# A change to a kernel

A Trainium2 kernel in Tile. Each change is traced through the code before it is run; then its result is given, and at the end why.

## The inputs

From the reference program:

~~~python
D_MODEL = 1024
BATCH = 1
SEQ = 512
DEPTH = 2
GRID_W = 64
CTX_LEN = 256
N_BRANCH = 4
BRANCH_W = 512
RW_HEADS = 8
RW_HEAD = 64
RW_C = RW_HEADS * RW_HEAD
RW_DECAY_LORA = 64
RW_ICLR_LORA = 64
RW_GN_EPS = 64e-5
RW_SHIFT_W = 3 * RW_C + RW_DECAY_LORA + RW_ICLR_LORA
CONV_CH = 512
CONV_K = 31
CONV_LN_EPS = 1e-5
WA_HEADS = 8
WA_KV_HEADS = 2
WA_HEAD = 64
WA_GROUP = WA_HEADS // WA_KV_HEADS
WINDOW = 128
BLOCK = 128
WA_SCALE = WA_HEAD ** -0.5
MLA_HEADS = 8
MLA_Q_RANK = 256
MLA_KV_RANK = 128
MLA_NOPE = 64
MLA_ROPE = 32
MLA_V = 64
MLA_SCALE = (MLA_NOPE + MLA_ROPE) ** -0.5
ROPE_BASE = 10000.0
NORM_EPS = 1e-6
IN_SPLITS = (
    ("rw", RW_SHIFT_W),
    ("cv_glu", 2 * CONV_CH),
    ("wa_q", WA_HEADS * WA_HEAD),
    ("wa_k", WA_KV_HEADS * WA_HEAD),
    ("wa_v", WA_KV_HEADS * WA_HEAD),
    ("mla_dq", MLA_Q_RANK),
    ("mla_dkv", MLA_KV_RANK),
    ("mla_kr", MLA_ROPE),
    ("z", N_BRANCH * BRANCH_W),
    ("gate", N_BRANCH * D_MODEL),
)
~~~

The reference program's inputs, by name, type and shape:

~~~text
x: float32 [1, 512, 1024]
c: float32 [1, 1024]
ctx: float32 [1, 256, 1024]
c_ctx: float32 [1024]
norm_w: float32 [2, 1024]
ada_w: float32 [2, 1024, 3072]
ada_b: float32 [2, 3072]
w_in: float32 [2, 1024, 10016]
rwkv_mu: float32 [2, 1664]
rwkv_w0: float32 [2, 2, 512]
rwkv_w_up: float32 [2, 2, 64, 512]
rwkv_a0: float32 [2, 2, 512]
rwkv_a_up: float32 [2, 2, 64, 512]
rwkv_k_k: float32 [2, 512]
rwkv_k_a: float32 [2, 512]
rwkv_r_k: float32 [2, 8, 64]
rwkv_gn_w: float32 [2, 512]
rwkv_gn_b: float32 [2, 512]
conv_w: float32 [2, 31, 512]
conv_b: float32 [2, 512]
conv_ln_w: float32 [2, 512]
conv_ln_b: float32 [2, 512]
attn_sink: float32 [2, 8]
mla_q_norm: float32 [2, 256]
mla_q_up: float32 [2, 256, 768]
mla_kv_norm: float32 [2, 128]
mla_kv_up: float32 [2, 128, 1024]
w_branch: float32 [2, 4, 512, 1024]
w_out: float32 [2, 1024, 1024]
final_norm_w: float32 [1024]
~~~

## The kernel

This version passes the check below. Parts that the changes do not touch are left out, as marked.

~~~python
import math
from contextlib import ExitStack
import numpy as np
import concourse.bass as bass
import concourse.tile as tile
from concourse import mybir
F32 = mybir.dt.float32
F32R = mybir.dt.float32r
BF16 = mybir.dt.bfloat16
AF = mybir.ActivationFunctionType
ALU = mybir.AluOpType
AX = mybir.AxisListType
PSUM = bass.MemoryType.PSUM
DRAM = bass.MemoryType.DRAM
D = 1024
KT = 8
TC, TX = 256, 512
TT_ = TC + TX
NL = 2
SEG_C, SEG_X = (0, TC), (TC, TT_)
C0 = math.exp(-0.5)
NCH = TT_ // 64
NCC = TC // 64
GT, GC, NG = 256, 4, 3
HALVES = [32 * h + 16 * m + j for m in range(2) for h in range(2) for j in range(16)]
TILES = {}
# ... lines 27 to 29 left out
        TILES[name] = len(cols)
# ... lines 31 to 37 left out
    glu = 1664
# ... lines 39 to 51 left out
    kr = dq + 384
# ... lines 53 to 69 left out
PAR = {}
# ... lines 71 to 93 left out
    add("mask", np.tile(np.concatenate([strict, incl], 1), (2, 1)))
# ... lines 95 to 123 left out
def pack(inp):
# ... lines 125 to 163 left out
    par[:, :, o:o + n] = A["final_norm_w"].reshape(8, 128).T[None]
    out["par"] = par
# ... lines 166 to 171 stand in the diff
        self.taps = taps or {}
        self.uid = 0
        nc = self.nc
        self.cp = es.enter_context(tc.tile_pool(name="const", bufs=1))
        self.hp = es.enter_context(tc.tile_pool(name="hx", bufs=KT))
        self.wp = es.enter_context(tc.tile_pool(name="w", bufs=2))
        self.ps = es.enter_context(tc.tile_pool(name="ps", bufs=1, space=PSUM))
        self.dr = es.enter_context(tc.tile_pool(name="dr", bufs=1, space=DRAM))
        self.cst = self.cp.tile([128, NCONST], F32, name="cst")
        nc.sync.dma_start(self.cst, a["cst"])
    def n(self, s):
        self.uid += 1
        return f"{s}_{self.uid}"
# ... lines 185 to 187 left out
    def pm(self, name, i=0, n=1):
        o, _ = PAR[name]
        return self.par[:, o + i:o + i + n]
    def pd(self, n=512):
        return self.ps.tile([128, n], F32, tag="d", name=self.n("d"), bufs=2)
    def pD(self, n):
        return self.psum("D", [128, 512], 4)[:, :n]
    def psum(self, tag, shape, bufs):
        return self.pp.tile(shape, F32, tag=tag, name=self.n(tag), bufs=bufs)
    def pA(self, shape):
        return self.psum("A", shape, 3)
# ... lines 199 to 209 left out
    def split_w(self, src, n=1024, pool=None, bufs=3, raws=None):
        nc, tc = self.nc, self.tc
        pool = pool or self.wp
        out = []
        for o in range(0, n, 512):
            raw = (raws or self.wp).tile([128, 512], F32, tag="raw", name=self.n("raw"), bufs=3)
            hi = pool.tile([128, 512], F32R, tag="wh", name=self.n("wh"), bufs=bufs)
            lo = pool.tile([128, 512], F32R, tag="wl", name=self.n("wl"), bufs=bufs)
            with tc.high_priority(PRIO[self.urgent]):
                nc.sync.dma_start(raw, src[:, o:o + 512])
                nc.scalar.copy(hi, raw)
# ... lines 221 to 232 stand in the diff
            ps = (psum or self.pd)(s1 - s0)
            outs.append(ps)
# ... lines 235 to 246 stand in the diff
        ws = [self.split_w(self.a["w_in"][l, TILES[nm]], pool=pool, bufs=6, raws=pool if l else None) for nm in names]
        self.urgent = 0
        for seg in (SEG_C, SEG_X):
            for nm, w in zip(names, ws):
                psum = None if seg == SEG_X and nm != "wa" else self.pD
                self.begun[nm, (seg,)] = self.dense(w, self.hx, (seg,), psum)
# ... lines 253 to 263 left out
    def ada(self, pool, bufs, psum, l, fts, mod, par):
        nc = self.nc
        m = min(2, len(fts))
        for g in range(0, len(fts), m):
            bank = psum([128, 130 * m])
# ... lines 269 to 278 left out
            o, _ = PAR["adab"]
# ... lines 280 to 284 left out
    def ada_later(self, pool, mods):
# ... lines 286 to 288 left out
        def load(i):
            raws.append(pool.tile([128, 512], F32, tag="araw", name=self.n("ada"), bufs=ARAW))
# ... lines 291 to 323 left out
        d = self.cp.tile([128, 64], F32, tag="dpar", name=self.n("dpar"), bufs=1)
        self.dp = {}
# ... lines 326 to 347 left out
        s0, s1 = (SEG_C, SEG_X)[j]
# ... lines 349 to 374 left out
    def rwkv(self, l, rp):
        nc = self.nc
        self.last = l == NL - 1
        self.low_engine = nc.gpsimd
        both = (SEG_C, SEG_X)
        early = (("f", TX + 2, FB), ("stg", TX, STG), ("cu", TX + 30, 1), ("cacc", TX, 1))
        for tag, n, bufs in (("KB", 1024, 4), ("KR", 1024, 4), ("v2", 512, 4), ("KBt", 512, 2), ("VU", 512, 2),
                             ("X0", 256, 2), ("Xc", 128, 2), ("M", 128, 3), ("MD", 128, 2), ("o0", 256, 1),
                             ("o1", 512, 1), ("gsq", 256, 1), ("gb", 256, 1)) + (early if l else ()) + (("G", 1024, 7),):
            rp.tile([128, n], F32, tag=tag, name=self.n(tag), bufs=bufs)
        self.TM = rp.tile([128, 2 * NCH, 64], F32, tag="TM", name=self.n("TM"), bufs=1)
        right = ExitStack()
        self.rq = rq = right.enter_context(self.tc.tile_pool(name=f"q{l}", bufs=1, side="right", reuse_waits="tile"))
        for tag, n, bufs in (("wup", 512, 1), ("wul", 512, 1), ("r", GT, RB), ("tmp", GT, 4), ("kk", GT, 1),
                             ("th", GT, 1), ("kd", GT, 2), ("big", 1024, 3)):
            rq.tile([128, n], F32, tag=tag, name=self.n(tag), bufs=bufs)
        wa = self.dr.tile([2, 128, TT_], F32, name=self.n("wa"))
        self.rkv = {}
        def lora(segs):
            for ps, (s0, s1) in zip(self.proj(l, "wa", segs), segs):
                both = rp.tile([128, 2, TX], F32, tag="KB", name=self.n("wab"), bufs=4)
# ... lines 396 to 398 left out
                nc.scalar.copy(hi.bitcast(F32R), x)
                nc.vector.tensor_tensor(out=x.bitcast(F32R), in0=x, in1=hi, op=ALU.subtract)
                nc.scalar.dma_start(wa[0, 0:64, s0:s1], hi[0:64])
                nc.scalar.dma_start(wa[0, 64:128, s0:s1], x[0:64])
# ... lines 403 to 411 stand in the diff
        if not self.last:
            self.rwkv_proj(l, rp, 0, "r", both)
        else:
            self.rwkv_proj(l, rp, 0, "r", (SEG_X,))
# ... lines 416 to 461 stand in the diff
    def stage(self, rp, n):
# ... lines 463 to 469 stand in the diff
            raw = self.rq.tile([128, 256], F32, tag="tmp", name=self.n("wraw"), bufs=4)
            hi, lo = (st[w][:, x].rearrange("p d c -> p (d c)") for w in ("wup", "wul"))
            nc.sync.dma_start(raw, self.a["w_up"][l, p][:, 256 * x:256 * x + 256])
            nc.scalar.copy(hi, raw)
            nc.vector.tensor_tensor(out=lo, in0=raw, in1=hi.bitcast(F32), op=ALU.subtract)
        st["Dl"] = rp.tile([128, 2, NCH], F32, tag="Dl", name=self.n("Dl"), bufs=2)
        st["bon"] = self.dr.tile([128, TT_], F32, tag="bon", name=self.n("bon"), bufs=2)
        return st
    def rwkv_prep(self, rp, g, wa, st):
        nc = self.nc
        p = st["p"]
        s0, s1 = GT * g, GT * g + GT
        n = GT
        readout = not (self.last and g == 0)
        for x in ((0,) if g == 0 else (1, 2) if g == 1 else ()):
            st["KB"][x] = rp.tile([128, 2, GC, 2, 64], F32, tag="KB", name=self.n("KB"), bufs=4)
            st["KR"][x] = rp.tile([128, GC, 2, 2, 64], F32, tag="KR", name=self.n("KR"), bufs=4)
            st["v2"][x] = rp.tile([128, GC, 2, 64], F32, tag="v2", name=self.n("v2"), bufs=4)
        dest = (g, (0, 2, 1)[g])
        ch = lambda ap: ap.rearrange("p (c t) -> p c t", t=64)
        T = lambda nm, tag="tmp", bufs=4: self.rq.tile([128, GT], F32, tag=tag, name=self.n(nm), bufs=bufs)
        V, S, P = nc.vector, nc.scalar, nc.gpsimd
# ... lines 492 to 495 left out
        k, v, xl, r = big[:, 0], big[:, 1], big[:, 2:4], T("r", "r", RB)
# ... lines 497 to 501 left out
        def lora(ps, x, d):
            nc.tensor.matmul(ps, lhsT=st["wup"][:, x, d], rhs=xl[:, x].bitcast(F32R), start=True, stop=False)
            nc.tensor.matmul(ps, lhsT=st["wul"][:, x, d], rhs=xl[:, x].bitcast(F32R), start=False, stop=True)
        nc.gpsimd.tensor_copy(st["v2"][dest[0]][:, :, 1, :], ch(v))
        S.copy(st["v2"][dest[1]][:, :, 0, :], ch(v)[:, ::-1, ::-1])
        sq = T("sq")
# ... lines 508 to 513 stand in the diff
        V.scalar_tensor_tensor(out=kk, in0=k, scalar=col("kk", p), in1=kk, op0=ALU.mult, op1=ALU.mult)
        kds = []
        for d in range(2):
            rv = (lambda ap: ap) if d == 0 else (lambda ap: ap[:, ::-1])
            KB, KR, c0 = st["KB"][dest[d]], st["KR"][dest[d]], GC * dest[d]
# ... lines 519 to 524 stand in the diff
            S.activation(kd, th, AF.Identity, bias=dcol("ka1", p), scale=dcol("kah", p))
            nc.vector.tensor_tensor(out=kd, in0=kd, in1=k, op=ALU.mult)
            kds.append(kd)
# ... lines 528 to 533 stand in the diff
            L = T("L")
            V.tensor_tensor_scan(out=L, data0=self.c("scan"), data1=lw, initial=0.0, op0=ALU.mult, op1=ALU.add)
            E = self.rq.tile([128, GC, 65], F32, tag="E", name=self.n("E"), bufs=1)
# ... lines 537 to 546 left out
            V.tensor_tensor(out=KB[:, d, :, xk, :], in0=ch(rv(kd)), in1=ch(en), op=ALU.mult)
            V.scalar_tensor_tensor(out=KB[:, d, :, xb, :], in0=ch(rv(th)), scalar=0.5, in1=ch(en),
                                   op0=ALU.mult, op1=ALU.mult)
        if readout:
            nc.vector.tensor_tensor(out=kds[0], in0=kds[0], in1=kds[1], op=ALU.add)
# ... lines 552 to 583 stand in the diff
        Gs = st["G"]
        nb = 2 * NCH
        T = lambda nm: self.rq.tile([128, 32, 32], F32, tag="big", name=self.n(nm), bufs=3)
        AT, B, X = T("AT"), T("B"), T("X")
        P.memset(AT[:, :, nb:32], 0.0)
        for x, G in enumerate(Gs):
            for d in range(2):
                for h in range(2):
                    b = slice(64 * d + 32 * h, 64 * d + 32 * h + 32)
# ... lines 593 to 599 stand in the diff
        for t in range(31, 0, -1):
            w = 32 - t
            tv = tmp[:, :t * w].rearrange("p (s c) -> p s c", c=w)
            V.tensor_tensor(out=tv, in0=B[:, t, 0:t].unsqueeze(2).to_broadcast([128, t, w]),
                            in1=X[:, t:t + 1, t:32].to_broadcast([128, t, w]), op=ALU.mult)
# ... lines 605 to 620 stand in the diff
                    a, b = slice(64 * d, 64 * d + 32), slice(64 * d + 32, 64 * d + 64)
                    nc.tensor.matmul(ps[b, q - q0, :], lhsT=Gq[q // 4][a, q % 4, d, 32:64], rhs=TA[a, q, :],
                                     start=True, stop=True)
# ... lines 624 to 629 stand in the diff
                    a, b = slice(64 * d, 64 * d + 32), slice(64 * d + 32, 64 * d + 64)
                    nc.tensor.matmul(ps[a, q - q0, :], lhsT=Y[b, q, :], rhs=U[b, q, :], start=True, stop=True)
            pss.append((q0, q1, ps))
        for d in range(2):
            b = slice(64 * d + 32, 64 * d + 64)
            if st["p"] == 0:
                P.tensor_scalar(out=TM[b, :, 0:32], in0=U[b, 0:nb, :], scalar1=0.0, scalar2=None, op0=ALU.mult)
            for h in range(2):
                b = slice(64 * d + 32 * h, 64 * d + 32 * h + 32)
                S.copy(TM[b, :, 32 * h:32 * h + 32], U[b, 0:nb, :])
# ... lines 640 to 649 stand in the diff
        half = (slice(0, 64), slice(64, 128))
        ident = self.c("ident")
        g, cl = c // GC, c % GC
        KB, v2, G = st["KB"][g], st["v2"][g], st["G"][c // 2]
        T = lambda nm, shape, bufs=2: rp.tile(shape, F32, tag=nm, name=self.n(nm), bufs=bufs)
        psa = self.pA([128, 2, 2, 128])
        psb = self.pA([128, 2, 2, 2, 64])
        for i in range(2):
            for d in range(2):
                nc.tensor.transpose(psa[:, i, d], KB[:, d, cl + i].rearrange("p a b -> p (a b)"), ident)
        for i in range(2):
            nc.tensor.transpose(psb[:, 0, i].rearrange("p a b -> p (a b)"),
                                v2[:, cl + i].rearrange("p a b -> p (a b)"), ident)
        KBt = T("KBt", [128, 2, 2, 2, 64])
        VU = T("VU", [128, 2, 2, 2, 64])
        X0 = T("X0", [128, 2, 2, 64])
        S.copy(KBt.rearrange("p i d j n -> p (i d j n)"), psa.rearrange("p i d n -> p (i d n)"))
# ... lines 667 to 672 stand in the diff
                    h = half[1 - d]
# ... lines 674 to 685 stand in the diff
        for i in range(2):
            M = st["M"]
            Ms.append(M)
# ... lines 689 to 695 stand in the diff
                    for d in range(2):
# ... lines 697 to 748 stand in the diff
        for g in range(1 if self.last else 0, NG):
            n = GT
            s0, s1 = GT * g, GT * g + GT
            b = 0 if g == 0 else s0 - TC
            x = st["o"][min(g, 1)][:, b:b + n]
            two = g == NG - 1
            bv = rp.tile([128, n], F32, tag="X0" if two else "gb", name=self.n("bl"), bufs=2 if two else 1)
# ... lines 756 to 766 stand in the diff
            V.tensor_tensor(out=x, in0=x, in1=sq, op=ALU.mult)
            S.activation(x, x, AF.Identity, bias=self.pm("gnb", p), scale=self.pm("gnw", p))
            V.tensor_tensor(out=x, in0=x, in1=bv, op=ALU.add)
            nc.sync.dma_start(self.y[0][:, p, s0:s1], x)
    def side_units(self, l, rp):
        nc = self.nc
        V, S = nc.vector, nc.scalar
        both = (SEG_C, SEG_X)
        full = both if l < NL - 1 else (SEG_X,)
        self.sp, self.cv = {}, self.dr.tile([128, 4, TT_], F32, name=self.n("cv"))
        def store(name, t, s0, s1):
            if name not in self.sp:
# ... lines 779 to 818 stand in the diff
                nc.gpsimd.memset(u[:, 0:15], 0.0)
                nc.gpsimd.memset(u[:, 15 + n:30 + n], 0.0)
                nc.sync.dma_start(u[:, 15:15 + n], self.sp[f"u{i}"][:, s0:s1])
# ... lines 822 to 833 stand in the diff
        wide = lambda ap: ap.unsqueeze(1).to_broadcast([128, 4, CN])
        for s0 in range(TC if l == NL - 1 else 0, TT_, CN)[::-1]:
# ... lines 836 to 860 left out
    def softmax(self, ap, rows, scale, sink=None):
        nc = self.nc
        V, S = nc.vector, nc.scalar
        n = len(rows)
        st = ap.tile([128, 6, 4], F32, tag="st", name=self.n("st"), bufs=3)
        m, nm, tot, e = st[:, 0], st[:, 1], st[:, 2], st[:, 3]
# ... lines 867 to 880 left out
        for i, (_, P) in enumerate(rows):
# ... lines 882 to 890 left out
        nk, nb = P.shape[1:3]
        with self.tc.manual_schedule(engines={mybir.EngineType.PE}):
# ... lines 893 to 905 left out
    def window_inputs(self, l):
        nc = self.nc
        self.wr = ExitStack()
        self.wq = ap = self.wr.enter_context(self.tc.tile_pool(name=f"wq{l}", bufs=1, side="right", reuse_waits="tile"))
        self.rt = ap.tile([128, 2 * TX + 256], F32, tag="rope", name=self.n("rope"), bufs=1)
        nc.sync.dma_start(self.rt[:, :2 * TX], self.a["rope"][:, :2 * TX])
        nc.sync.dma_start(self.rt[:, 2 * TX:], self.a["rope"][:, 3 * TX:])
        self.ak = ap.tile([128, TT_], F32, tag="ak", name=self.n("ak"), bufs=1)
        nc.sync.dma_start(self.ak, self.sp["ak"])
        self.aq = self.window_queries(TC, TT_)
        self.av = ap.tile([128, TT_], F32, tag="av", name=self.n("av"), bufs=1)
        nc.sync.dma_start(self.av, self.sp["av"])
        wide = ap.tile([128, 2 * TT_], F32, tag="akh", name=self.n("qr"), bufs=1)
        self.partners = [self.rotated("ak")] + [self.rotated(f"q{i}", wide[:, TX * i:TX * i + TX]) for i in range(3)]
# ... lines 920 to 930 left out
    def window_rope(self):
        nc = self.nc
        rt = self.rt
        cos, sin = rt[:, 0:TX], rt[:, TX:2 * TX]
        self.mk = mk = self.wq.tile([128, 3, 128], BF16, tag="wmask", name=self.n("wmask"), bufs=1)
        nc.vector.tensor_copy(mk[:, 0:2], rt[:, 2 * TX:].rearrange("p (a b) -> p a b", a=2))
        nc.vector.tensor_copy(mk[:, 2], self.c("ident"))
        for i, x in enumerate([self.ak[:, TC:]] + [self.aq[:, j] for j in range(4)]):
            t = self.partners[i] if i < 4 else self.rotated("q3")
            nc.vector.tensor_tensor(out=t, in0=t, in1=sin, op=ALU.mult)
            nc.vector.tensor_tensor(out=x, in0=x, in1=cos, op=ALU.mult)
            nc.gpsimd.tensor_tensor(out=x, in0=x, in1=t, op=ALU.add)
            if i == 3:
                self.window_keys()
# ... lines 945 to 951 left out
    def window(self, l, ap, nxt):
        nc = self.nc
        V, S, P_ = nc.vector, nc.scalar, nc.gpsimd
        both = (SEG_C, SEG_X)
        full = both if l < NL - 1 else (SEG_X,)
        ident = self.c("ident")
        k, v, mk = self.ak, self.av, self.mk
        sk8 = self.cp.tile([128, 8], F32, tag="sk8", name=self.n("sk8"), bufs=1)
        V.tensor_scalar(out=sk8, in0=self.pm("sink", 0, 8), scalar1=8.0, scalar2=None, op0=ALU.mult)
# ... lines 961 to 972 left out
        units = 0
# ... lines 974 to 1004 left out
        for seg in full[::-1]:
# ... lines 1006 to 1009 left out
            for b in range(nb):
# ... lines 1011 to 1014 left out
                for kv in range(2):
                    P = ap.tile([128, 5, 4, 128], F32, tag="aP", name=self.n("aP"), bufs=2)[:, :nk]
# ... lines 1017 to 1030 left out
    def hilo(self, pool, src, tag, rows=128, bufs=1):
# ... lines 1032 to 1037 left out
    def mla(self, l, ap):
        nc = self.nc
        V, S, P_ = nc.vector, nc.scalar, nc.gpsimd
        both = (SEG_C, SEG_X)
        full = both if l < NL - 1 else (SEG_X,)
        ident = self.c("ident")
        rp = ap.tile([128, TX], F32, tag="rope", name=self.n("ropem"), bufs=1)
# ... lines 1045 to 1072 left out
        for s0, s1 in both:
# ... lines 1074 to 1079 left out
        wh, wl = weights(self.a["kv_up"][l][:, 512:1024], "mw")
# ... lines 1081 to 1088 left out
        kr = load("kr", TC, TT_, "mqh")
        t = ap.tile([128, TX], F32, tag="mtmp", name=self.n("mt"), bufs=1)
        V.tensor_tensor(out=t[rr], in0=kr[96:128], in1=rp[96:128], op=ALU.mult)
        V.tensor_tensor(out=kr[rr], in0=kr[rr], in1=rp[rr], op=ALU.mult)
        V.tensor_tensor(out=kr[rr], in0=kr[rr], in1=t[rr], op=ALU.add)
        S.copy(Kh[rr, TC:], kr[rr])
        V.tensor_tensor(out=Kl[rr, TC:], in0=kr[rr], in1=Kh[rr, TC:].bitcast(F32), op=ALU.subtract)
        kc = load("kr", 0, TC, "mqh")
        S.copy(Kh[rr, :TC], kc[rr])
        V.tensor_tensor(out=Kl[rr, :TC], in0=kc[rr], in1=Kh[rr, :TC].bitcast(F32), op=ALU.subtract)
# ... lines 1099 to 1107 left out
        for s0, s1 in full[::-1]:
# ... lines 1109 to 1115 left out
            for hp in range(4):
# ... lines 1117 to 1119 left out
                for hh in range(2):
# ... lines 1121 to 1150 left out
                    P = P.rearrange("p k i q -> p (k i q)")[:, :nk * n].rearrange("p (k i q) -> p k i q", i=nb, q=128)
# ... lines 1152 to 1157 left out
    def merge(self, l, mp, gp, order, nmp, nxt):
        nc = self.nc
        V, S, P_ = nc.vector, nc.scalar, nc.gpsimd
        segs = (SEG_C, SEG_X) if l < NL - 1 else (SEG_X,)
        t0, t1 = segs[0][0], segs[-1][1]
# ... lines 1163 to 1197 left out
        last = l == NL - 1
        self.low_engine = nc.vector
        op = es.enter_context(self.tc.tile_pool(name=f"o{l}", bufs=1, reuse_waits="tile"))
        if not last:
            self.pp = nmp.enter_context(self.tc.tile_pool(name=f"ps0{l + 1}", bufs=1, space=PSUM, reuse_waits="tile"))
            self.np = nmp.enter_context(self.tc.tile_pool(name=f"nm{l + 1}", bufs=1, side="right", reuse_waits="tile"))
# ... lines 1204 to 1214 left out
        V.tensor_scalar(out=g, in0=self.mod[:, 16:24, :], scalar1=0.25, scalar2=None, op0=ALU.mult)
# ... lines 1216 to 1218 left out
        steps = [(f, segs) for f in range(4)] + [(f, (h,)) for h in parts for f in range(4, 8)]
        acc = gp.tile([128, TT_], F32, tag="zt", name=self.n("sqs"), bufs=1)
        sums = {h: self.pr.tile([128, h[1] - h[0]], F32, tag=f"R{i}", name=self.n("R"), bufs=1)
                for i, h in enumerate(parts)}
        for f, sg in steps:
# ... lines 1224 to 1267 left out
    def run(self):
# ... lines 1269 to 1271 left out
        xt, held = [], ExitStack()
        xp = held.enter_context(tc.tile_pool(name="x0", bufs=1))
# ... lines 1274 to 1279 left out
        nxt = self.layer_params(0)
# ... lines 1281 to 1288 left out
        acc = xp.tile([128, TT_], F32, name="sqs")
# ... lines 1290 to 1295 left out
        for ps, (s0, s1) in zip(sums, (SEG_C, SEG_X)):
# ... lines 1297 to 1302 left out
        for l in range(NL):
# ... lines 1304 to 1310 left out
            if l == 0:
                nxt = self.layer_params(1)
            held = ExitStack()
            mp = held.enter_context(tc.tile_pool(name=f"m{l}", bufs=1, reuse_waits="tile"))
            with tc.tile_pool(name=f"g{l}", bufs=1, reuse_waits="tile") as gp:
# ... lines 1316 to 1327 left out
            if l < NL - 1:
                x1 = self.dr.tile([KT, 128, TT_], F32, name="x1")
# ... lines 1330 to 1337 left out
ARAW = 2
ASTEP = 1
# ... lines 1340 to 1346 stand in the diff
def kernel(**inputs):
    import concourse.bacc as _bacc
    from concourse.bass_utils import run_bass_kernel_spmd as _run
# ... lines 1350 to 1359 left out
~~~

## The check

Each version is built for the chip and then run in the instruction-level simulator with its race detector on. The run must end, and the outputs must be finite and agree with the reference within bounds. A version can fail by a data race, a semaphore race, a deadlock, NaN or inf, wrong values, a read of memory that it has not written, or a refusal by the build. The simulator fills memory that was never written with NaN and refuses most reads of bytes that still belong to an earlier tile. Tile gives a tile its slot at its first write; tiles of one tag take their slots in the order in which the code first writes them, while other ready work may be reordered; a deadlock over slots is found when the kernel is built. The race detector takes semaphore waits and drains, with what follows from them, as order. Queue order serves between TensorE's matmuls and transposes, except in the row-tile case below; on another engine it does not order a compute instruction's write after an earlier compute instruction's read, whatever the distance. It also counts as data races, when nothing orders them, two engines on one PSUM bank and 32-partition quadrant, reads included; two matmuls from different row tiles of one tiling mode into one bank and quadrant; and two Pool instructions in which different Q7 cores both read or both write the same 16 partitions, the cores being counted from each operand's start partition. A wait on an engine's compute instruction covers its earlier compute instructions. Most reads of SBUF or PSUM bytes last written under another tensor's name are refused, padding included.

## Change 1, to the kernel above

~~~diff
--- before.py
+++ after.py
@@ -166,6 +166,12 @@
     out["cst"] = CONST
     out["rope"] = ROPE
     return {k: np.ascontiguousarray(v) for k, v in out.items()}
+def drain(steps):
+    while True:
+        try:
+            next(steps)
+        except StopIteration as e:
+            return e.value
 class Net:
     def __init__(self, es, tc, a, out, taps=None):
         self.es, self.tc, self.nc, self.a, self.out = es, tc, tc.nc, a, out
@@ -221,12 +227,18 @@
                 self.low_engine.tensor_tensor(out=lo, in0=raw, in1=hi.bitcast(F32), op=ALU.subtract)
             out.append((hi, lo))
         return out
-    def mm3(self, ps, wh, wl, xh, xl, first, last):
+    def passes(self, ps, wh, wl, xh, xl, first, last):
         mm = self.nc.tensor.matmul
+        n = xh.shape[-1]
+        yield n
         mm(ps, lhsT=wh, rhs=xh, start=first, stop=False)
+        yield n
         mm(ps, lhsT=wh, rhs=xl, start=False, stop=False)
+        yield n
         mm(ps, lhsT=wl, rhs=xh, start=False, stop=last)
-    def dense(self, w, xs, segs, psum=None):
+    def mm3(self, *args):
+        drain(self.passes(*args))
+    def dense_steps(self, w, xs, segs, psum=None):
         outs = []
         nk = len(xs)
         for s0, s1 in segs:
@@ -235,12 +247,33 @@
             for h, (wh, wl) in enumerate(w):
                 for i in range(4):
                     k, c = 4 * h + i, slice(128 * i, 128 * i + 128)
-                    self.mm3(ps, wh[:, c], wl[:, c], xs[k][0][:, s0:s1], xs[k][1][:, s0:s1], k == 0, k == nk - 1)
+                    yield from self.passes(ps, wh[:, c], wl[:, c], xs[k][0][:, s0:s1], xs[k][1][:, s0:s1], k == 0, k == nk - 1)
         return outs
-    def proj(self, l, name, segs):
+    def dense(self, *args):
+        return drain(self.dense_steps(*args))
+    def proj_steps(self, l, name, segs):
         if (name, segs) in self.begun:
             return self.begun.pop((name, segs))
-        return self.dense(self.split_w(self.a["w_in"][l, TILES[name]]), self.hx, segs)
+        return (yield from self.dense_steps(self.split_w(self.a["w_in"][l, TILES[name]]), self.hx, segs))
+    def proj(self, *args):
+        return drain(self.proj_steps(*args))
+    def pull(self, columns):
+        self.debt += columns
+        while self.debt > 0 and self.flow:
+            n = next(self.flow[0], None)
+            if n is None:
+                self.flow.pop(0)
+            else:
+                self.debt -= n
+                self.left -= n
+        if not self.flow:
+            self.debt = 0
+    def queue(self, steps, columns, at=None):
+        self.flow.insert(len(self.flow) if at is None else at, steps)
+        self.left += columns
+    def finish(self, steps):
+        while any(x is steps for x in self.flow):
+            self.pull(512)
     def begin(self, l, pool):
         names = ("wa", "k0", "v0")
         self.urgent = BP[l]
@@ -403,9 +436,7 @@
                 nc.scalar.dma_start(wa[1, 0:64, s0:s1], x[64:128])
                 nc.scalar.dma_start(wa[1, 64:128, s0:s1], hi[64:128])
         units = self.side_units(l, rp)
-        def fill(n):
-            for _ in range(min(n, len(units))):
-                units.pop(0)()
+        self.flow, self.debt, self.left, self.last_tap = [], 0, 0, None
         for segs in ((SEG_C,), (SEG_X,)):
             lora(segs)
             self.rwkv_proj(l, rp, 0, "kv", segs)
@@ -416,46 +447,94 @@
         self.urgent = 1
         st = self.rwkv_state(l, rp, 0)
         for g in range(NG):
-            self.rwkv_prep(rp, g, wa, st)
-        self.rwkv_gram(rp, st)
-        self.rwkv_factors(st, *self.rwkv_inverse(rp, st))
+            drain(self.rwkv_prep(rp, g, wa, st))
+        st["G"] = []
+        for c in range(0, NCH, 2):
+            self.rwkv_gram(rp, st, c)
+        diag = self.rwkv_inverse(rp, st)
+        self.rwkv_factors(st, *diag)
         self.rwkv_proj(l, rp, 1)
-        fill(FILL[0])
-        for p in range(4):
-            nxt = None
-            if p < 3:
-                nxt = self.rwkv_state(l, rp, p + 1)
-                self.rwkv_prep(rp, 0, wa, nxt)
-            for c in (0, 2, 4, 6):
-                self.rwkv_chunk(rp, st, c)
-            if nxt:
-                for g in range(1, NG):
-                    self.rwkv_prep(rp, g, wa, nxt)
-            self.rwkv_chunk(rp, st, 8)
-            if nxt:
-                self.rwkv_gram(rp, nxt)
-                diag = self.rwkv_inverse(rp, nxt)
-            self.rwkv_chunk(rp, st, 10)
-            if nxt:
-                self.rwkv_factors(nxt, *diag)
-            if p == 2:
-                right.close()
-                self.window_inputs(l)
-            self.rwkv_post(rp, p, st)
-            if p == 3:
-                self.window_rope()
-            if p < 2:
-                self.rwkv_proj(l, rp, p + 2)
-            fill(FILL[p + 1])
-            st = nxt
-        fill(len(units))
-    def rwkv_proj(self, l, rp, p, names="kvr", segs=(SEG_C, SEG_X)):
+        for steps, _ in units[:FIRST]:
+            drain(steps)
+        self.conv_taps(l, rp, 0, diag[-1])
+        for unit in units[FIRST:]:
+            self.queue(*unit)
+        with self.tc.manual_schedule(engines={mybir.EngineType.PE}):
+            st["front"] = drain(self.chunk_front(rp, st, 0))
+            for p in range(4):
+                st = self.rwkv_pair(l, rp, p, st, wa, right)
+            while self.flow:
+                self.pull(512)
+    def rwkv_pair(self, l, rp, p, st, wa, right):
+        nxt = small = proj = None
+        if p < 3:
+            nxt = self.rwkv_state(l, rp, p + 1)
+            nxt["G"] = []
+            small = self.rwkv_prep(rp, 0, wa, nxt)
+        if p < 2:
+            proj = self.rwkv_proj_steps(l, rp, p + 2)
+            self.queue(proj, 24 * TT_ * 3 - (24 * TC if self.last else 0), min(1, len(self.flow)))
+        gap = max(GAP_MIN, (self.left - (3 - p) * (WAIT + SLACK)) // (42 * (3 - p) + 36))
+        for c in (0, 2, 4, 6):
+            for n, _ in enumerate(self.rwkv_chunk(rp, st, c)):
+                if small and n in (1, 3, 4):
+                    next(small, None)
+                if nxt and c == 6 and n in (1, 4):
+                    self.rwkv_gram(rp, nxt, 2 * (n // 3))
+                self.pull(gap)
+            if small and c == 2:
+                drain(small)
+                small = None
+        small = []
+        if nxt:
+            small = [self.rwkv_prep(rp, g, wa, nxt) for g in range(1, NG)]
+        for _ in self.rwkv_chunk(rp, st, 8):
+            self.pull(gap)
+            for _ in range(2):
+                while small and next(small[0], True):
+                    small.pop(0)
+                if small:
+                    self.pull(gap)
+        for steps in small:
+            drain(steps)
+        diag = None
+        if nxt:
+            for c in range(4, NCH, 2):
+                self.rwkv_gram(rp, nxt, c)
+                self.pull(GRAM_GAP)
+            diag = self.rwkv_inverse(rp, nxt)
+            self.conv_taps(l, rp, p + 1, diag[-1])
+        before = self.left
+        for _ in self.rwkv_chunk(rp, st, 10):
+            self.pull(gap)
+        for _ in self.rwkv_post(rp, p, st):
+            self.pull(POST_GAP)
+        if nxt:
+            nxt["front"] = drain(self.chunk_front(rp, nxt, 0))
+        if p == 3:
+            self.window_rope()
+        if proj:
+            self.finish(proj)
+        if nxt:
+            self.pull(max(0, WAIT - (before - self.left)))
+            self.rwkv_factors(nxt, *diag)
+            self.pull(FACTOR_GAP)
+        if p == 2:
+            for name in ("ak", "av", "q0", "q1", "q2", "q3"):
+                assert name in self.sp, name
+            right.close()
+            self.window_inputs(l)
+        return nxt
+    def rwkv_proj(self, *args):
+        drain(self.rwkv_proj_steps(*args))
+    def rwkv_proj_steps(self, l, rp, p, names="kvr", segs=(SEG_C, SEG_X)):
         nc = self.nc
         for nm in names:
             sg = (SEG_X,) if self.last and nm == "r" else segs
             if (nm, p) not in self.rkv:
                 self.rkv[nm, p] = self.dr.tile([128, TT_], F32, tag=f"{nm}mix", name=self.n(f"{nm}mix"), bufs=4)
-            for ps, (s0, s1) in zip(self.proj(l, f"{nm}{p}", sg), sg):
+            pss = yield from self.proj_steps(l, f"{nm}{p}", sg)
+            for ps, (s0, s1) in zip(pss, sg):
                 t = self.stage(rp, s1 - s0)
                 self.shift_mix(rp, ps, 4 * "rkv".index(nm) + p, t)
                 nc.sync.dma_start(self.rkv[nm, p][:, s0:s1], t)
@@ -463,7 +542,7 @@
         return rp.tile([128, TX], F32, tag="stg", name=self.n("stg"), bufs=STG)[:, :n]
     def rwkv_state(self, l, rp, p):
         nc = self.nc
-        st = {"p": p, "KB": {}, "KR": {}, "v2": {}, "M": None, "o": {}, "c": None}
+        st = {"p": p, "KB": {}, "KR": {}, "v2": {}, "M": None, "o": {}}
         st["wup"] = self.rq.tile([128, 2, 2, 128], F32R, tag="wup", name=self.n("wup"), bufs=1)
         st["wul"] = self.rq.tile([128, 2, 2, 128], F32R, tag="wul", name=self.n("wul"), bufs=1)
         for x in range(2):
@@ -508,6 +587,7 @@
         S.activation(sq, k, AF.Square, scale=col("kk", p))
         ps = self.pE([128, n])
         nc.tensor.matmul(ps, lhsT=self.c("blk"), rhs=sq, start=True, stop=True)
+        yield
         kk = T("kk", "kk", 1)
         V.tensor_scalar(out=kk, in0=ps, scalar1=1e-24, scalar2=None, op0=ALU.max)
         V.reciprocal(kk, kk)
@@ -519,6 +599,7 @@
             dc = 4 * d + p
             ps = self.pE([128, n])
             lora(ps, 1, d)
+            yield
             th = T("th", "th", 1)
             S.activation(th, ps, AF.Tanh, bias=dcol("a0h", dc), scale=0.5)
             kd = T("kd", "kd", 2)
@@ -528,6 +609,7 @@
             V.scalar_tensor_tensor(out=th, in0=th, scalar=1.0, in1=kk, op0=ALU.add, op1=ALU.mult)
             ps = self.pE([128, n])
             lora(ps, 0, d)
+            yield
             lw = T("lw")
             S.activation(rv(lw), ps, AF.Tanh, bias=dcol("w0h", dc), scale=0.5)
             V.tensor_scalar(out=lw, in0=lw, scalar1=-0.5 * C0, scalar2=-0.5 * C0, op0=ALU.mult, op1=ALU.add)
@@ -552,32 +634,31 @@
             V.scalar_tensor_tensor(out=kds[0], in0=r, scalar=col("rk", p), in1=kds[0], op0=ALU.mult, op1=ALU.mult)
             ps = self.pE([128, n])
             nc.tensor.matmul(ps, lhsT=self.c("blk"), rhs=kds[0], start=True, stop=True)
+            yield
             bv = T("bv")
             V.tensor_tensor(out=bv, in0=v, in1=ps, op=ALU.mult)
             nc.sync.dma_start(st["bon"][:, s0:s1], bv)
-    def rwkv_gram(self, rp, st):
+    def rwkv_gram(self, rp, st, c):
         nc = self.nc
         mask = self.c("mask")
-        st["G"] = []
-        for c in range(0, NCH, 2):
-            x, cl = c // GC, c % GC
-            KB, KR = st["KB"][x], st["KR"][x]
-            w = 64 if (self.last and x == 0) else 128
-            G = rp.tile([128, 2, 2, 2, 128], F32, tag="G", name=self.n("G"), bufs=NCH // 2 + 1)
-            st["G"].append(G)
-            pss = [self.pA([128, 2, 2, 128]) for j in range(2)]
-            for i in range(2):
-                for d in range(2):
-                    for j in range(2):
-                        rows = slice(64 * j, 64 * j + 64)
-                        nc.tensor.matmul(pss[j][:, i, d, :w],
-                                         lhsT=KB[rows, d, cl + i].rearrange("p a b -> p (a b)"),
-                                         rhs=KR[rows, cl + i, 0:w // 64, d, :],
-                                         start=True, stop=True)
-            for j, ps in enumerate(pss):
-                nc.vector.tensor_tensor(out=G[:, j, :, :, :w].rearrange("p i d w -> p (i d) w"),
-                                        in0=ps[:, :, :, :w].rearrange("p i d w -> p (i d) w"),
-                                        in1=mask[:, :w].unsqueeze(1).to_broadcast([128, 4, w]), op=ALU.mult)
+        x, cl = c // GC, c % GC
+        KB, KR = st["KB"][x], st["KR"][x]
+        w = 64 if (self.last and x == 0) else 128
+        G = rp.tile([128, 2, 2, 2, 128], F32, tag="G", name=self.n("G"), bufs=NCH // 2 + 1)
+        st["G"].append(G)
+        pss = [self.pA([128, 2, 2, 128]) for j in range(2)]
+        for i in range(2):
+            for d in range(2):
+                for j in range(2):
+                    rows = slice(64 * j, 64 * j + 64)
+                    nc.tensor.matmul(pss[j][:, i, d, :w],
+                                     lhsT=KB[rows, d, cl + i].rearrange("p a b -> p (a b)"),
+                                     rhs=KR[rows, cl + i, 0:w // 64, d, :],
+                                     start=True, stop=True)
+        for j, ps in enumerate(pss):
+            nc.vector.tensor_tensor(out=G[:, j, :, :, :w].rearrange("p i d w -> p (i d) w"),
+                                    in0=ps[:, :, :, :w].rearrange("p i d w -> p (i d) w"),
+                                    in1=mask[:, :w].unsqueeze(1).to_broadcast([128, 4, w]), op=ALU.mult)
     def rwkv_inverse(self, rp, st):
         nc = self.nc
         V, S, P = nc.vector, nc.scalar, nc.gpsimd
@@ -593,7 +674,10 @@
                     S.copy(AT[b, :, 4 * x:4 * x + 4].rearrange("p t q -> p q t"),
                            G.rearrange("p j i d t -> p (j i) d t")[b, :, d, 32 * h:32 * h + 32])
         flat = lambda t: t.rearrange("p a b -> p (a b)")
-        V.transpose(out=flat(B), in_=flat(AT))
+        first = V.transpose(out=flat(B), in_=flat(AT))
+        if self.last_tap is not None:
+            self.tc.add_manual_dep(first.ins, self.last_tap.name, mybir.DependencyInfo(
+                mybir.DependencyClass.NoSync, mybir.DependencyReason.DATA), reason="taps")
         P.memset(X, 0.0)
         P.memset(flat(X)[:, ::33], 1.0)
         tmp = self.rq.tile([128, 256], F32, tag="Xt", name=self.n("Xt"), bufs=1)
@@ -605,16 +689,16 @@
             V.tensor_tensor(out=X[:, 0:t, t:32], in0=X[:, 0:t, t:32], in1=tv, op=ALU.subtract)
         U, TA = T("U"), T("TA")
         V.transpose(out=TA.rearrange("p q s -> p s q"), in_=X)
-        V.transpose(out=U.rearrange("p q t -> p t q"), in_=X.rearrange("p s t -> p t s"))
-        return U, TA
-    def rwkv_factors(self, st, U, TA):
+        last = V.transpose(out=U.rearrange("p q t -> p t q"), in_=X.rearrange("p s t -> p t s"))
+        return U, TA, last.ins
+    def rwkv_factors(self, st, U, TA, _):
         nc = self.nc
         S, P = nc.scalar, nc.gpsimd
         TM, nb = self.TM, 2 * NCH
         Y = self.rq.tile([128, 32, 32], F32, tag="big", name=self.n("Y"), bufs=3)
         Gq = [G.rearrange("p j i d t -> p (j i) d t") for G in st["G"]]
-        pss = []
-        for q0, q1 in ((0, 16), (16, 24)):
+        ranges = ((0, 16), (16, 24))
+        for q0, q1 in ranges:
             ps = self.pA([128, q1 - q0, 32])
             for q in range(q0, q1):
                 for d in range(2):
@@ -624,6 +708,9 @@
             for d in range(2):
                 b = slice(64 * d + 32, 64 * d + 64)
                 S.copy(Y[b, q0:q1, :], ps[b])
+        self.pull(FACTOR_GAP)
+        pss = []
+        for q0, q1 in ranges:
             ps = self.pA([128, q1 - q0, 32])
             for q in range(q0, q1):
                 for d in range(2):
@@ -640,10 +727,6 @@
             a = slice(64 * d, 64 * d + 32)
             for q0, q1, ps in pss:
                 S.mul(TM[a, q0:q1, 32:64], ps[a], -1.0)
-    def rwkv_chunk(self, rp, st, c):
-        cur = st["c"] or self.chunk_front(rp, st, c)
-        st["c"] = self.chunk_front(rp, st, c + 2) if c + 2 < NCH else None
-        self.chunk_back(rp, st, c, *cur)
     def chunk_front(self, rp, st, c):
         nc = self.nc
         V, S, mm = nc.vector, nc.scalar, nc.tensor.matmul
@@ -667,6 +750,7 @@
         for d in range(2):
             h = half[1 - d]
             V.tensor_copy(VU[h, d], psb[h, 0])
+        yield
         for i in range(2):
             for j in range(2):
                 for d in range(2):
@@ -674,12 +758,13 @@
                     mm(psb[half[d], 1, i, j], lhsT=G[h, j, i, d, 0:64], rhs=VU[h, d, i, j], start=True, stop=True)
         S.mul(X0, psb[:, 1], -1.0)
         return KBt, VU, X0
-    def chunk_back(self, rp, st, c, KBt, VU, X0):
-        nc, tc = self.nc, self.tc
+    def rwkv_chunk(self, rp, st, c):
+        nc = self.nc
         V, S, P, mm = nc.vector, nc.scalar, nc.gpsimd, nc.tensor.matmul
         half = (slice(0, 64), slice(64, 128))
         g, cl = c // GC, c % GC
         KR, G, TM, Dl = st["KR"][g], st["G"][c // 2], self.TM, st["Dl"]
+        KBt, VU, X0 = st["front"]
         T = lambda nm, shape, bufs=2: rp.tile(shape, F32, tag=nm, name=self.n(nm), bufs=bufs)
         read = not (self.last and g == 0)
         Ms = []
@@ -689,7 +774,8 @@
             D = Dl[:, :, c + i:c + i + 1]
             bank = self.pB([128, 2, 512])
             z = bank[:, :, 0:64]
-            u, q = (bank[:, x, 64:192].rearrange("p (a b) -> p a b", a=2) for x in range(2))
+            u = [bank[half[d], d, 64:192].rearrange("p (a b) -> p a b", a=2) for d in range(2)]
+            q = bank[:, 1, 192:320].rearrange("p (a b) -> p a b", a=2)
             X = X0[:, i]
             if M is not None:
                 for j in range(2):
@@ -697,52 +783,60 @@
                         mm(z[half[d], j], lhsT=KR[half[j], cl + i, 0, d, :], rhs=M[half[j], d], start=True, stop=True)
                 X = T("Xc", [128, 2, 64])
                 V.tensor_tensor(out=X, in0=X0[:, i], in1=z, op=ALU.subtract)
+                yield
             for j in range(2):
                 for d in range(2):
                     h = half[d]
-                    mm(u[h, j], lhsT=TM[h, 2 * c + 2 * j + i, :], rhs=X[h, j], start=True, stop=True)
-            S.copy(VU[half[0], 0, i], u[half[0]])
-            V.tensor_copy(VU[half[1], 1, i], u[half[1]])
-            if c + i == NCH - 1:
-                break
-            for d in range(2):
-                for j in range(2):
-                    mm(q[half[j], d], lhsT=KBt[:, i, d, j], rhs=VU[:, d, i, j], start=True, stop=True)
-            st["M"] = M2 = T("M", [128, 2, 64], 3)
-            if M is None:
-                V.tensor_tensor(out=M2, in0=q, in1=D.to_broadcast([128, 2, 64]), op=ALU.mult)
-                continue
-            MD = T("MD", [128, 2, 64])
-            nc.gpsimd.tensor_tensor(out=MD, in0=M, in1=D.to_broadcast([128, 2, 64]), op=ALU.mult)
-            for d in range(2):
-                V.scalar_tensor_tensor(out=M2[:, d], in0=q[:, d], scalar=D[:, d], in1=MD[:, d],
-                                       op0=ALU.mult, op1=ALU.add)
-        if not read:
-            return
-        po = self.pA([128, 2, 2, 64])
-        with tc.manual_schedule(engines={mybir.EngineType.PE}):
+                    mm(u[d][:, j], lhsT=TM[h, 2 * c + 2 * j + i, :], rhs=X[h, j], start=True, stop=True)
+            S.copy(VU[half[0], 0, i], u[0])
+            V.tensor_copy(VU[half[1], 1, i], u[1])
+            if i == 0 and c + 2 < NCH:
+                front = self.chunk_front(rp, st, c + 2)
+                next(front)
+            elif c + 2 < NCH:
+                st["front"] = drain(front)
+            yield
+            if c + i < NCH - 1:
+                for d in range(2):
+                    for j in range(2):
+                        mm(q[half[j], d], lhsT=KBt[:, i, d, j], rhs=VU[:, d, i, j], start=True, stop=True)
+                st["M"] = M2 = T("M", [128, 2, 64], 3)
+                if M is None:
+                    V.tensor_tensor(out=M2, in0=q, in1=D.to_broadcast([128, 2, 64]), op=ALU.mult)
+                else:
+                    MD = T("MD", [128, 2, 64])
+                    nc.gpsimd.tensor_tensor(out=MD, in0=M, in1=D.to_broadcast([128, 2, 64]), op=ALU.mult)
+                    for d in range(2):
+                        V.scalar_tensor_tensor(out=M2[:, d], in0=q[:, d], scalar=D[:, d], in1=MD[:, d],
+                                               op0=ALU.mult, op1=ALU.add)
+            if i == 0:
+                yield
+        if read:
+            po = self.pA([128, 2, 2, 64])
             for i in range(2):
-                m0 = Ms[i]
                 for d in range(2):
                     for j in range(2):
                         mm(po[half[j], d, i], lhsT=VU[:, d, i, j], rhs=G[:, j, i, d, 64:128],
-                           start=True, stop=m0 is None)
-                    if m0 is not None:
-                        for j in range(2):
-                            mm(po[half[j], d, i], lhsT=m0[half[j], d], rhs=KR[half[j], cl + i, 1, d, :],
-                               start=False, stop=True)
-        sg, e0, e1 = (0, 0, NCC) if g == 0 else (1, NCC, NCH)
-        if c == e0:
-            st["o"][sg] = rp.tile([128, 64 * (e1 - e0)], F32, tag=f"o{sg}", name=self.n("o"), bufs=1)
-        o = st["o"][sg]
-        for d in range(2):
-            t0 = 64 * (c - e0 if d == 0 else e1 - 2 - c)
-            dst = o[:, t0:t0 + 128] if d == 0 else o[:, t0:t0 + 128][:, ::-1]
-            dst = dst.rearrange("p (i t) -> p i t", t=64)
-            if c < (e0 + e1) // 2:
-                S.copy(dst, po[:, d])
-            else:
-                V.tensor_tensor(out=dst, in0=dst, in1=po[:, d], op=ALU.add)
+                           start=(i, d) == (0, 0), stop=False)
+            for i in range(2):
+                for d in range(2):
+                    for j in range(2):
+                        if Ms[i] is not None:
+                            mm(po[half[j], d, i], lhsT=Ms[i][half[j], d], rhs=KR[half[j], cl + i, 1, d, :],
+                               start=False, stop=(i, d) == (1, 1))
+            sg, e0, e1 = (0, 0, NCC) if g == 0 else (1, NCC, NCH)
+            if c == e0:
+                st["o"][sg] = rp.tile([128, 64 * (e1 - e0)], F32, tag=f"o{sg}", name=self.n("o"), bufs=1)
+            o = st["o"][sg]
+            for d in range(2):
+                t0 = 64 * (c - e0 if d == 0 else e1 - 2 - c)
+                dst = o[:, t0:t0 + 128] if d == 0 else o[:, t0:t0 + 128][:, ::-1]
+                dst = dst.rearrange("p (i t) -> p i t", t=64)
+                if c < (e0 + e1) // 2:
+                    S.copy(dst, po[:, d])
+                else:
+                    V.tensor_tensor(out=dst, in0=dst, in1=po[:, d], op=ALU.add)
+        yield
     def rwkv_post(self, rp, p, st):
         nc = self.nc
         V, S = nc.vector, nc.scalar
@@ -756,11 +850,13 @@
             nc.sync.dma_start(bv, st["bon"][:, s0:s1])
             ps = self.pE([128, n])
             nc.tensor.matmul(ps, lhsT=self.c("blk"), rhs=x, start=True, stop=True)
+            yield
             V.scalar_tensor_tensor(out=x, in0=ps, scalar=-1.0 / 64, in1=x, op0=ALU.mult, op1=ALU.add)
             sq = rp.tile([128, n], F32, tag="X0" if two else "gsq", name=self.n("gsq"), bufs=2 if two else 1)
             S.activation(sq, x, AF.Square)
             ps = self.pE([128, n])
             nc.tensor.matmul(ps, lhsT=self.c("blk"), rhs=sq, start=True, stop=True)
+            yield
             V.tensor_scalar(out=sq, in0=ps, scalar1=1.0 / 64, scalar2=64e-5, op0=ALU.mult, op1=ALU.add)
             S.activation(sq, sq, AF.Sqrt)
             V.reciprocal(sq, sq)
@@ -779,40 +875,46 @@
                 self.sp[name] = self.dr.tile([128, TT_], F32, tag="sp" + name, name=self.n("sp" + name), bufs=1)
             nc.sync.dma_start(self.sp[name][:, s0:s1], t)
         def plain(name, segs):
-            for ps, (s0, s1) in zip(self.proj(l, name, segs), segs):
+            pss = yield from self.proj_steps(l, name, segs)
+            for ps, (s0, s1) in zip(pss, segs):
                 t = self.stage(rp, s1 - s0)
                 S.copy(t, ps)
                 store(name, t, s0, s1)
         def glu(i):
             ts = []
-            for ps, (s0, s1) in zip(self.proj(l, f"gb{i}", full), full):
+            pss = yield from self.proj_steps(l, f"gb{i}", full)
+            for ps, (s0, s1) in zip(pss, full):
                 ts.append(self.stage(rp, s1 - s0))
                 S.activation(ts[-1], ps, AF.Tanh, scale=0.5)
-            for t, ps, (s0, s1) in zip(ts, self.proj(l, f"ga{i}", full), full):
+            pss = yield from self.proj_steps(l, f"ga{i}", full)
+            for t, ps, (s0, s1) in zip(ts, pss, full):
                 V.scalar_tensor_tensor(out=t, in0=t, scalar=1.0, in1=ps, op0=ALU.add, op1=ALU.mult)
                 store(f"u{i}", t, s0, s1)
-            self.conv_taps(l, rp, i)
         def gate(b, i):
-            for ps, (s0, s1) in zip(self.proj(l, f"z{b}{i}", full), full):
+            pss = yield from self.proj_steps(l, f"z{b}{i}", full)
+            for ps, (s0, s1) in zip(pss, full):
                 t = self.stage(rp, s1 - s0)
                 S.activation(t, ps, AF.Tanh, scale=0.5)
                 V.scalar_tensor_tensor(out=t, in0=t, scalar=1.0, in1=ps, op0=ALU.add, op1=ALU.mult)
                 store(f"z{b}{i}", t, s0, s1)
         def mix(b, f):
-            for ps, (s0, s1) in zip(self.proj(l, f"g{b}{f}", full), full):
+            pss = yield from self.proj_steps(l, f"g{b}{f}", full)
+            for ps, (s0, s1) in zip(pss, full):
                 t = self.stage(rp, s1 - s0)
                 S.activation(t, ps, AF.Tanh, scale=0.5)
                 store(f"g{b}{f}", t, s0, s1)
-        units = [lambda i=i: glu(i) for i in range(4)]
-        units += [lambda a=a: plain(*a) for a in (("ak", both), ("av", both), ("q0", full), ("q1", full), ("q2", full),
-                                                  ("q3", full), ("dkv", both), ("kr", both), ("dq0", full), ("dq1", full))]
-        units += [lambda b=b, i=i: gate(b, i) for b in range(4) for i in range(4)]
-        units += [lambda f=f: mix(*f) for f in AHEAD[l]]
+        one = lambda segs: 24 * sum(s1 - s0 for s0, s1 in segs)
+        units = [(glu(i), 2 * one(full)) for i in range(4)]
+        units += [(plain(nm, segs), one(segs)) for nm, segs in (
+            ("ak", both), ("av", both), ("q0", full), ("q1", full), ("q2", full),
+            ("q3", full), ("dkv", both), ("kr", both), ("dq0", full), ("dq1", full))]
+        units += [(gate(b, i), one(full)) for b in range(4) for i in range(4)]
+        units += [(mix(*f), one(full)) for f in AHEAD[l]]
         return units
-    def conv_taps(self, l, rp, i):
+    def conv_taps(self, l, rp, i, after):
         nc, tc = self.nc, self.tc
         V, S = nc.vector, nc.scalar
-        with tc.high_priority(-1000000):
+        with tc.high_priority(-1000000), tc.issue_after(after):
             for s0, s1 in (SEG_C, SEG_X) if l < NL - 1 else (SEG_X,):
                 n = s1 - s0
                 u = rp.tile([128, TX + 30], F32, tag="cu", name=self.n("cu"), bufs=1)
@@ -822,12 +924,16 @@
                 acc = rp.tile([128, TX], F32, tag="cacc", name=self.n("cacc"), bufs=1)[:, :n]
                 for k in range(31):
                     w = self.pm("cw", 31 * i + k)
-                    if k == 0:
-                        V.tensor_scalar(out=acc, in0=u[:, 0:n], scalar1=w, scalar2=self.dp["cb2"][:, i:i + 1],
-                                        op0=ALU.mult, op1=ALU.add)
-                    else:
-                        V.scalar_tensor_tensor(out=acc, in0=u[:, k:n + k], scalar=w, in1=acc, op0=ALU.mult, op1=ALU.add)
+                    for x0 in range(0, n, TC):
+                        x1 = x0 + TC
+                        if k == 0:
+                            V.tensor_scalar(out=acc[:, x0:x1], in0=u[:, x0:x1], scalar1=w, scalar2=self.dp["cb2"][:, i:i + 1],
+                                            op0=ALU.mult, op1=ALU.add)
+                        else:
+                            t = V.scalar_tensor_tensor(out=acc[:, x0:x1], in0=u[:, x0 + k:x1 + k], scalar=w,
+                                                       in1=acc[:, x0:x1], op0=ALU.mult, op1=ALU.add)
                 nc.sync.dma_start(self.cv[:, i, s0:s1], acc)
+        self.last_tap = t.ins
     def conv_norm(self, l, cp):
         nc = self.nc
         V, S, P_ = nc.vector, nc.scalar, nc.gpsimd
@@ -1340,7 +1446,10 @@
 PRIO = (0, 1000000)
 FB, STG = 2, 2
 RB = 1
-FILL = (3, 3, 5, 7, 10)
+FIRST = 3
+GAP_MIN = 1536
+WAIT, SLACK = 72000, 9000
+GRAM_GAP, POST_GAP, FACTOR_GAP = 1024, 3072, 2048
 AHEAD = tuple([(2, 7 - i) for i in range(n)] for n in (3, 8))
 WA_SCALE = 64 ** -0.5
 MLA_SCALE = 96 ** -0.5
~~~

### Trace

1. Hunks in order.
 - `drain` runs a generator to its end.
 - `mm3`, `dense` and `proj` become generators that yield column counts. `pull`, `queue` and `finish` feed a list `self.flow` (PSUM tag `d`, weight tags `raw`/`wh`/`wl`).
 - `fill` is gone; `FIRST` units are drained and the rest queued. PE runs under one manual schedule. `rwkv_pair` replaces the loop body.
 - `rwkv_prep` and `rwkv_post` yield after their `pE` matmuls.
 - `rwkv_gram` handles one chunk pair per call (tags `G`, `A`).
 - `rwkv_inverse` gains a NoSync edge to `last_tap`; `rwkv_factors` pulls between its phases.
 - `chunk_front` yields midway. In `rwkv_chunk`, `u` spreads over two banks, `q` moves to columns 192:320 of bank 1, and `po` gets one start per half.
 - Side units become generators with column counts. `conv_taps` is cut into 256 columns under `issue_after`. New constants follow.

2. `passes` and `pull`. `yield n` comes before each `mm`, so the following `next` issues it. With debt 1536 and n=512, three `next` calls bring it to 0. Exhaustion gives `None` and a pop. Can `finish` spin? `pull(512)` raises debt by 512, while a step overshoots by less than 512, so every second call at worst advances. It ends. Before any `queue`, the first `rwkv_factors` calls `pull` with `self.flow` = [], set ahead of `lora`; debt returns to 0. Hidden callers of `mm3` with keywords cannot be checked.

3. `proj_steps` with a begun entry returns without a yield; its `yield from` still makes it a generator and `drain` returns `e.value`. In flow, only `flow[0]` advances, and `proj` enters at index 1, behind a unit possibly half done. Could `stg` (2 slots) lock? `glu` holds both `ts` across `ga`, but no other unit starts until it is popped. `d` has 2 slots: `gb` results are read by the Tanh before `ga` writes. Each hold is released by earlier code.

4. `rwkv_pair`, p=0. `rwkv_state` for p+1 writes `wup`/`wul` (1 slot each) after every prep of p has been traced. `KB` has 4 slots: three of p and x=0 of p+1. Groups x=1,2 are first written during chunk 8; their slots need KB[0] and KB[1], last read by the fronts of chunks 2 and 6. `KR` is read through chunk 6 for those groups, also earlier code. `v2` is the same. Preps are called in sequence: `next(small[0], True)` gives None on a yield and True at the end, which pops. A `pE` result held over a yield meets no second printed `pE` user: post starts after the preps are drained.

5. `G`: `NCH // 2 + 1` = 7 slots. At c=6, n=1 gives gram 0 (the seventh); n=4 gives `2 * (4 // 3)` = 2, needing G[0], last read in chunk 0. Grams 4,6,8,10 follow chunk 8 and need G[1]..G[4], read through chunk 8. G[5] stays for chunk 10. 6+1 = 7, exactly. KB[0] of p+1 is ready, since `drain(small)` ran at c=2.

6. `A` has 3 slots. At c=6, n=1, `chunk_front(8)` is suspended with `psb` open; `psa` was already copied to `KBt`. Gram takes the third slot, then psa's slot after `S.copy(KBt...)`. Does that copy wait on anything later? It needs a `KBt` slot (2): chunk 4's, last read by q of chunk 4. No cycle. At n=4 `psb` is closed by `S.mul(X0, ...)`, so two are again free.

7. `rwkv_chunk` banks. z writes half[d], bank j, from row tile j. u writes half[d], bank d, from row tile d. So bank 0 sees only rows 0:64 and bank 1 only rows 64:128: no two row tiles of one mode in a bank. q uses K=128 in bank 1, a different tiling, and its first matmuls need the ScalarE copy of `u[0]` in `VU`; VectorE's read of `u[1]` is in bank 1 of the same tile, and Tile serializes that same-bank pair; the PE write therefore follows both readers. Columns 0:64, 64:192, 192:320 are disjoint. Starts clear bits, but z, u and q accumulate nothing.

8. `po`: [128,2,2,64] is 1 KiB, one bank. Start falls at (i,d)=(0,0) for j=0 and j=1, so each 64-partition half is cleared once. By the Trainium skill's PSUM page, `first_mm` clears the whole bank over written quadrants, so the later VU matmuls without start find clear bits and overwrite; the M matmuls then add. At c=0, Ms[0] is None and its regions keep only the first term, correctly. Those regions lack a stop of their own, but each half's last matmul has `stop=(i, d) == (1, 1)`, and the same page says `last_mm` has no observable effect on hardware. M row tiles j write half j only.

9. `M` has 3 slots: Ms[0], Ms[1] and the new M2. The next chunk's M2 needs Ms[0]'s, freed by `po`, issued earlier. `VU` and `X0` have 2: at the write for c+2, those of c-2 are finished. Does post's `X0` use block? At the last g, bv and gsq take both after chunk 10; the next front is traced after post drains, so it waits only on earlier code.

10. `chunk_front(nxt, 0)` before `rwkv_factors`: it reads KB, v2, G and VU, not TM. Factors overwrite TM after chunk 10's u matmuls. `big` has 3: U, TA and Y in X's slot; the next prep follows factors. `right.close()` comes after factors, the last `rq` user; post and chunks use `rp`.

11. Taps. `issue_after(diag[-1])` puts taps i after the i-th inverse, and the next inverse's first transpose goes after `last_tap`. Both edges point back in the code on VectorE, so no loop. The cut: x0=256, k=30 reads up to 542 = TX+30 columns, in bounds; acc halves are disjoint and each starts with k=0. Is u3 stored in time? glu(3) heads the flow, and `finish(proj)` at p=0 requires its completion. u0..u2 come from `FIRST`.

12. The assert at p=2. Layer 0 needs glu3 36864, six plains 110592 and two projections 110592: about 258k columns. The first gap is (626688-243000)//162 = 2368, and about 29 chunk pulls give some 69k before the preps' extra pulls. `WAIT` also forces 72000 from chunk 10 on. Three pairs exceed 400k. Layer 1 needs about 209k against at least three times 120k. It holds.

13. Weighing. No fault was followed to a failure. The riskiest access is the shared-start accumulation in `po`, closed by `start=(i, d) == (0, 0)` being issued first in both halves under the manual PE order. Next is the seven-slot `G` ring, closed by grams 4 onward coming after chunk 8. What remains open is hidden callers and the scheduler's treatment of manual order with low-priority taps. The forecast is a pass.

Verdict before the run: it passes the check (chance of passing: 77 in 100).

### Result

The version passed the check.

## Why change 1 passed

A near version deadlocked:

~~~text
DeadlockException: Deadlock detected!
Tile dpar_2898_16627 (needed by I-16628, InstTensorScalarPtr from kernel.py::364) is waiting for a slot of tag 'dpar' of pool 'const' (bufs=1); all of that tag's slots are held by dpar_94_496.
Tile sk8_4247_23848 (needed by I-23849, InstTensorScalarPtr from kernel.py::1066) is waiting for a slot of tag 'sk8' of pool 'const' (bufs=1); all of that tag's slots are held by sk8_1512_8966.
Tile f_792_4523 (needed by I-4524, InstMemset from kernel.py::402) is waiting for a slot of tag 'f' of pool 'p10' (bufs=2); all of that tag's slots are held by f_760_4322, f_762_4330.
[cut]
~~~

From that version to this one:

~~~diff
--- before.py
+++ after.py
@@ -508,8 +508,8 @@
         for _ in self.rwkv_chunk(rp, st, 10):
             self.pull(gap)
+        for _ in self.rwkv_post(rp, p, st):
+            self.pull(POST_GAP)
         if nxt:
             nxt["front"] = drain(self.chunk_front(rp, nxt, 0))
-        for _ in self.rwkv_post(rp, p, st):
-            self.pull(POST_GAP)
         if p == 3:
             self.window_rope()
@@ -818,5 +818,5 @@
                     for j in range(2):
                         mm(po[half[j], d, i], lhsT=VU[:, d, i, j], rhs=G[:, j, i, d, 64:128],
-                           start=(i, d) == (0, 0), stop=Ms[i] is None)
+                           start=(i, d) == (0, 0), stop=False)
             for i in range(2):
                 for d in range(2):
@@ -824,5 +824,5 @@
                         if Ms[i] is not None:
                             mm(po[half[j], d, i], lhsT=Ms[i][half[j], d], rhs=KR[half[j], cl + i, 1, d, :],
-                               start=False, stop=True)
+                               start=False, stop=(i, d) == (1, 1))
             sg, e0, e1 = (0, 0, NCC) if g == 0 else (1, NCC, NCH)
             if c == e0:
~~~

The tightest place is tag `X0`, with two slots. At the last group of `rwkv_post` both `bv` and `gsq` take `X0` (`bufs=2 if two else 1`), and `chunk_front(rp, nxt, 0)` writes an `X0` too.

The line order keeps this right: `for _ in self.rwkv_post(rp, p, st)` is exhausted before `nxt["front"] = drain(...)`. The front's `X0` then waits only for post's two tiles, which earlier code releases.

The near version had the front first. Its `X0` is held until the u matmuls of the next pair's chunk 0 and the later read of `X0[:, i]`. `bv` takes the other slot and is read only after `sq`, so `gsq` has none. The `blk` matmul on `sq` comes before chunk 0 in TensorE's order, and `manual_schedule(engines={mybir.EngineType.PE})` forbids passing it, so the wait is circular. The rule comes from the code and Tile's slot rule, not a skill page.

The printed message names `dpar`, `sk8` and `f` and is cut before any `X0`; those are likely work stuck behind TensorE. The `stop` edits cannot make a slot wait, and the near version got no program to test them.

In the kernel before the change, post was also traced before the next pair's first front.

On a chip. No chip run of this version is shown, and a pass in the simulator leaves that open.

The trace in hindsight. Step 9 decided it: "bv and gsq take both after chunk 10; the next front is traced after post drains". The last step nevertheless ranked `po` and the `G` ring as the riskiest, not `X0`.

Step 1 is loose in saying that `mm3`, `dense` and `proj` become generators: the generators are `passes`, `dense_steps` and `proj_steps`, and those three drain them. Step 2 gives a looser bound than the code in "every second call at worst advances": n is at most 512 and the loop steps only while debt is positive, so debt stays at -511 or more and every `pull(512)` advances.

The column sums of step 12 recount: 626688, 2368, 258048 and 208896.

The pass settles, for the simulator, the `po` starts, the assert on `self.sp` and the tap edges. The hidden `pE` slots, other callers of `mm3` and `shift_mix` lay in left-out lines; step 13 left hidden callers open.

To carry over. When a change fixes TensorE's order or moves a first write earlier, count per tag the tiles live at once, borrowed tags included, and check that each slot's last reader comes before the instruction that needs that slot.
